# A change to a kernel

A Trainium2 kernel in raw Bass. Each change is traced through the code before it is run; then its result is given, and at the end why.

## The inputs

From the reference program:

~~~python
D_MODEL = 1024
BATCH = 1
SEQ = 512
DEPTH = 1
MEM_LEN = 256
A_HEADS = 8
A_HEAD_DIM = 64
A_WIDTH = A_HEADS * A_HEAD_DIM
MOBA_BLOCK = 256
MOBA_TOPK = 3
Q_BLOCK = 128
G_HEADS = 4
G_WIDTH = D_MODEL - A_WIDTH
G_HEAD_V = G_WIDTH // G_HEADS
G_KEY_WIDTH = G_WIDTH // 2
G_HEAD_K = G_KEY_WIDTH // G_HEADS
G_GATE_RANK = 16
G_GATE_NORM = 16.0
G_CHUNK = 64
MIX_WIDTH = A_WIDTH + G_WIDTH
IN_SPLITS = (A_WIDTH, A_WIDTH, A_WIDTH, G_KEY_WIDTH, G_KEY_WIDTH, G_WIDTH, G_GATE_RANK, G_WIDTH)
IN_COLS = 3 * A_WIDTH + 2 * G_KEY_WIDTH + G_WIDTH + G_GATE_RANK + G_WIDTH
X_HEADS = 4
X_HEAD_DIM = D_MODEL // X_HEADS
D_FF = 4 * D_MODEL
RP_BUCKETS = 32
RP_MAX_DIST = 128
EPS = 1e-6
GMLP_WIDTH = 512
GMLP_GROUPS = 4
GMLP_GROUP_DIM = GMLP_WIDTH // GMLP_GROUPS
CHUNK = 128
ATTN_PATTERNS = ((128, 1), (512, 4), (2048, 16))
N_ATTN_GROUPS = len(ATTN_PATTERNS)
HEADS_PER_GROUP = 4
HEAD_DIM = 128
ATTN_GROUP_WIDTH = HEADS_PER_GROUP * HEAD_DIM
ROPE_DIM = HEAD_DIM // 4
def setup_inputs(seed=0):
    out = dict(first_inputs(seed))
    for name, value in second_inputs(seed + 1).items():
        if name != "x":
            out[name + "_2"] = value
    return out
def setup_inputs(seed=0):
    import zlib
    import numpy as np
    out = dict(_drawn_inputs(seed))
    spreads = {}
    factors = {'norm_xattn': 8.0,
     'norm_mem': 6.001,
     'b_gate_2': 8.0,
     'ln_v_bias_2': 5.854,
     'norm_mlp': 3.855}
    for name, (base, spread) in spreads.items():
        noise = np.random.default_rng([zlib.crc32(name.encode()), seed]).standard_normal(out[name].shape)
        drawn = base * np.exp(spread * noise) if base else spread * noise
        out[name] = __import__('jax').numpy.asarray(drawn.astype(out[name].dtype))
    for name, factor in factors.items():
        out[name] = (out[name] * factor).astype(out[name].dtype)
    return out
~~~

## The kernel

This version passes the check below. Parts that the changes do not touch are left out, as marked.

~~~python
import math
from contextlib import ExitStack
from itertools import chain
import numpy as np
import concourse.bass as bass
from concourse import mybir
F32 = mybir.dt.float32
F32R = mybir.dt.float32r
I32 = mybir.dt.int32
ACT = mybir.ActivationFunctionType
ALU = mybir.AluOpType
AX = mybir.AxisListType
P = 128
T = 512
TT = T // P
D = 1024
KC = D // P
M = 256
# ... lines 19 to 23 left out
FF = 4096
# ... lines 25 to 27 left out
RADIUS = 64
# ... lines 29 to 33 left out
LEVELS = (64, 32, 16, 8, 4, 2, 1)
WORDS = 1024
# ... lines 36 to 44 left out
NCOLS = _at
# ... lines 46 to 50 left out
def stream_groups():
# ... lines 52 to 64 left out
    out += [("w_branch_a_2", 0, 512, 0, D), ("w_branch_b_2", 0, 512, 0, D)]
    out += [("w_out_2", 0, D, 512 * n, 512) for n in range(2)]
    out += mlp("w_up_2", "w_down_2")
    return out
GROUPS = stream_groups()
# ... lines 70 to 78 stand in the diff
class Step:
    def __init__(self, kind, banks, fill, *, n=0, h=0, p=None, out=None, major=None, src=None, dst=None, rows=KC,
                 half=0, first=False, splits=(), ready=None, bank=0, blk=0, mid=None,
                 after=None, tiles=TT, gains=(), chunks=(), row=None, row_n=0, qk_ready=None,
                 of=None, fused=(), units=(), tiles_free=(), held=None, roped=None, packed=None, rstd=None, xn=None, hi=None, xrows=None, smax=None, merged=None, nmax=None, part=None, sum_a=None, sq=None, nth=0, halved=False, mode=None, made=None, splits_lo=None, yg=None, banks_of=(0, TT), mean=None, sq_sum=None, last=False):
        self.kind, self.banks, self.fill = kind, banks, fill
        self.n, self.h, self.p = n, h, p
        self.out, self.major, self.src, self.dst = out, major, src, dst
        self.rows, self.half, self.bank, self.blk, self.mid = rows, half, bank, blk, mid
        self.first, self.splits = first, splits
        self.ready, self.qk_ready, self.after = ready, qk_ready, after
        self.tiles, self.gains, self.chunks, self.row, self.row_n = tiles, gains, chunks, row, row_n
        self.of = of
        self.fused = fused
        self.units, self.tiles_free, self.held = units, tiles_free, held
        self.roped, self.packed, self.rstd, self.xn, self.hi, self.xrows, self.smax, self.merged = (
            roped, packed, rstd, xn, hi, xrows, smax, merged)
        self.part, self.sum_a, self.sq = part, sum_a, sq
        self.nth, self.halved, self.mode, self.made = nth, halved, mode, made
        self.yg, self.banks_of = yg, banks_of
        self.last = last
# ... lines 100 to 102 left out
class Schedule:
# ... lines 104 to 108 left out
        self.n_units, self.slot, self.n_raw, self.n_down = 0, 0, 0, 0
# ... lines 110 to 122 left out
    def count(self, name, n):
        c = [self.counts.get(name, 0), 0]
        self.counts[name] = c[0] + n
        if self.body is not None:
            self.open.append((c, ("count", name)))
        return c
    def add(self, kind, banks=(), counts=(), **more):
        fields = dict(more)
        for name, n in dict(counts).items():
            fields[name] = self.count(name, n)
        st = Step(kind, list(banks), [self.fill(b) for b in banks], **fields)
        (self.items if self.body is None else self.body).append(st)
        return st
# ... lines 136 to 143 left out
        self.slot = (self.slot + 1) % 8
# ... lines 145 to 149 left out
        out, first = [], self.n_units
# ... lines 151 to 178 left out
        elif kind in UNITS:
# ... lines 180 to 183 left out
        self.before = (list(self.fills), dict(self.counts), self.group, self.n_units, self.n_raw, self.n_down)
# ... lines 185 to 205 left out
        for u, slot in zip(self.coming, self.again):
# ... lines 207 to 209 left out
        self.slot = (self.again[-1] + 1) % 8
# ... lines 211 to 216 left out
    def bank_steps(self, out, major, src, rows=KC, banks=4, halves=1, ready=None, blk=0, mid=None, dst=None, p=None,
# ... lines 218 to 225 left out
        steps = halves * banks
        free = [] if g == 0 else [(b, self.fills_of(b)) for b in ((3, 5) if pairs else (self.last_bank,))]
        for i in range(steps):
# ... lines 229 to 259 left out
            st = self.add("gemm", [bank], counts, out=out, major=major, src=src, rows=rows, half=half,
                          first=(b == 0), splits=splits, splits_lo=splits_lo, units=[self.placed(u) for u in self.mine],
                          ready=ready if i == (1 if pairs else steps - 1 if fused else 0) else None, bank=bank, nth=b, halved=halves_ready, blk=blk, mid=mid, dst=dst, p=p,
                          after=after, part=self.count("lo_a", 0))
# ... lines 264 to 288 left out
    def products(self, dst, first=False, last=False):
        g = self.group
        self.group += 1
        self.mine = self.coming
        self.coming = self.units_of(g + 1)
        if self.body is not None and self.group == self.before[2] + 4:
            for u, slot in zip(self.coming, self.again):
                u.slot = slot
        place = {u.slot: j for j, u in enumerate(self.mine)}
        ends = []
        squared = self.count("sq", 0)
        if last:
            sums, held = None, self.count("lo_a", 4)
            self.add("whole", held=held, sq=squared, dst="act")
        else:
# ... lines 304 to 310 stand in the diff
                after = place.get(u.slot, -1)
                if after + 1 == j:
                    splits.append(self.split_of(u, [ends[after]] if after >= 0 else [(3, self.fills_of(3))]))
            ends.append((bank + 1, self.cell(self.fills[bank + 1] + 1, ("bank", bank + 1))))
            yield self.add("product", banks, n=j, dst=dst, first=first, last=last, splits=splits,
                           units=[self.placed(self.mine[j])], held=held, of=ends, sum_a=sums, sq=squared)
        self.last_bank = bank + 1
def at(count, turn, plus=0):
    value, growth = count
    if turn is None or growth == 0:
        return value + plus
    assert value + plus > 0
    return turn * growth + (value + plus)
# ... lines 324 to 332 left out
def make_schedule():
# ... lines 334 to 336 left out
    def go(steps, n):
        for _ in range(n):
            next(steps, None)
# ... lines 340 to 344 left out
        st = s.add("scale", counts={"rstd": 1, "xn": 1}, src=src, n=tt)
# ... lines 346 to 350 left out
    def transposed(tiles, gains, dst, src, of=None):
        chunks = [4, 5, 6, 7, 0, 1, 2, 3] if src == "mix" else list(range(KC))
        st = s.add("turn", range(KC), {"hi": KC}, tiles=tiles, gains=gains, dst=dst, src=src, chunks=chunks,
                   ready=all_out() if src == "mix" else None, of=of)
        return [(chunks.index(c), st.fill[chunks.index(c)], 1) for c in range(KC)]
    def norm(gain, dst, tiles=TT, of=None):
# ... lines 357 to 360 left out
        sq = s.add("square", counts={"sq_sum": 1}, mode=mode, n=tt, half=half, row_n=row_n, made=made, ready=[(st.bank, st.fill[0], 1)])
# ... lines 362 to 366 left out
    def moments(mode, tt, yg=None):
        st = s.add("moments", (), {"rstd": 1}, mode=mode, n=tt, yg=yg, mean=s.added["mix" if mode == "mix" else (mode, tt)])
        s.rstd_at[mode, tt] = st.rstd[0]
    def apply(mode, tt, halves=(0, 1)):
        counts = {"final": {"xn": 1}, "mix": {"xrows": 2}, "last": {}}[mode]
        from_psum = mode == "mix"
        st = s.add("apply", (), counts, mode=mode, n=tt, chunks=halves, rstd=[s.rstd_at[mode, tt], 0],
                   made=None if from_psum else [s.gained[mode, tt], 0], ready=s.gained[mode, tt] if from_psum else None)
# ... lines 375 to 379 left out
        st = s.add("again", (), {"rstd": 1, "sq_sum": 2}, n=tt, xrows=s.applied[tt], mean=s.added["again", tt])
        s.rstd_at["again", tt] = st.rstd[0]
    def gain(tt):
        st = s.add("gain", (), {"xn": 2}, n=tt, rstd=[s.rstd_at["again", tt], 0])
# ... lines 384 to 386 left out
        st = s.add("turn2", (b, b + 1), mode=mode, n=tt, xn=s.scaled_at[tt])
        s.turned[tt] = st
        return filled_by(st)
    def turned(tt, sides=(0, 1), lowered_too=True):
# ... lines 391 to 394 left out
    def lowered(tt, sides=(0, 1)):
# ... lines 396 to 398 left out
        for tt in range(TT):
# ... lines 400 to 403 left out
    def all_out():
        return [(b, s.fills_of(b), 0) for b in range(8)]
    def filled_by(st):
        return [(b, f, 1) for b, f in zip(st.banks, st.fill)]
    def run_mlp(dst, after_last, last):
        def up(after=None):
            s.gemm("up", "T", "act", pairs=True, dst=dst, after=after)
        def down(first=False):
            for _ in s.products(dst, first):
                pass
        sums = s.count("sum_a", 4)
        s.add("parts", held=s.count("lo_a", 7), sum_a=sums, sq=s.count("sq", 0), dst=dst)
        up()
        down(first=True)
        up()
        down()
        s.begin_loop((CHUNKS - 4) // 2)
        for _ in range(2):
# ... lines 422 to 444 stand in the diff
    act_ready = norm("norm_mix", "act", of="opening")
# ... lines 446 to 450 left out
    steps = s.bank_steps("vg", "tok", "act")
# ... lines 452 to 454 left out
    last = len(LEVELS)
    s.levels = {last: s.add("level", SIDE, n=last, qk_ready=qk_ready)}
    go(steps, 4)
    steps = chain(s.bank_steps("rg", "tok", "act"), s.bank_steps("qa", "T", "act"), s.bank_steps("ka", "T", "act"),
                  s.bank_steps("va", "tok", "act", banks_at=(0, 1, 2, 0)))
# ... lines 460 to 471 left out
    for tt in range(MT):
# ... lines 473 to 486 left out
        st = s.add("mem_turn", banks, {"hi": len(chunks)}, chunks=chunks, xn=s.scaled)
# ... lines 488 to 498 left out
    steps = chain(s.bank_steps("kx", "T", "memT", ready=mem_ready, blk=0, banks_at=(0, 1, 0, 1)),
                  s.bank_steps("kx", "T", "memT", blk=1, banks_at=(0, 1, 0, 1)),
                  s.bank_steps("vx", "tok", "memT", banks=2, blk=0), s.bank_steps("vx", "tok", "memT", banks=2, blk=1))
# ... lines 502 to 530 left out
    st = s.add("og_turn", (4, 5, 6, 7), {"hi": 4})
# ... lines 532 to 538 left out
    steps = s.bank_steps("qx", "T", "act", ready=act_ready, blk=0)
# ... lines 540 to 543 left out
    steps = s.bank_steps("qx", "T", "act", blk=1)
# ... lines 545 to 554 left out
    xo = s.ahead(s.bank_steps("add", "tok", "mid", dst="x", blk=0, in_parts=True))
# ... lines 556 to 570 left out
    tile_by_tile(s.bank_steps("add", "tok", "mid", dst="x", blk=1), lambda tt: scale("x", tt, "evac"))
# ... lines 572 to 576 left out
        for dst in ("q", "k"):
            yield from s.bank_steps("rope", "T", "act", halved=halved if dst == "q" else None, of=of, dst=dst, p=p, after=roped[0])
            roped[0] = s.add("rope", counts={"roped": 1, "packed": 0}, dst=dst, p=p).roped
    def first_end(steps):
        turned_at = [None] * TT
        for tt in range(TT):
# ... lines 583 to 598 left out
        of = []
# ... lines 600 to 602 left out
        turned_at[3] = turn2("final", 3)
        turned(3)
        s.add("half", of=of, ready=[], banks_of=(3, 4))
        s.add("row2", counts={"rstd": 1, "xrows": TT}, made=[s.gained["final", 0], 0])
# ... lines 607 to 613 stand in the diff
        v_ready, mine = ready(), roped[0]
        qk_banks = lambda h: (4, 5) if p == 0 else (4 + h % 2,)
        t_banks = (4, 5) if p == 0 else (6,)
        steps = project(p + 1) if p + 1 < PATTERNS else s.bank_steps("v", "tok", "act")
# ... lines 618 to 641 left out
    steps = s.bank_steps("gate", "T", "act", blk=0)
    go(steps, 4)
    s.add("ybsum", ready=attended)
    steps = s.bank_steps("gate", "T", "act", blk=1)
# ... lines 646 to 658 left out
    first = list(s.bank_steps("mix", "tok", "act", ready=merged_ready, blk=0))
    guard("mix", ("sq_mix", first[-1].yg), (4, 8), EPS)
    steps, turned_at = s.bank_steps("mix", "tok", "act", blk=1), []
    for tt in range(TT):
        st = next(steps)
# ... lines 664 to 679 left out
    of = []
    s.add("half", of=of, ready=turned_at[0] + turned_at[1], banks_of=(0, 2))
# ... lines 682 to 688 stand in the diff
            square("last", tt, 0, next(steps), 5)
            if tt >= 1:
                apply("last", tt - 1, (0,) if tt == TT - 1 else (0, 1))
            if tt == TT - 1:
                guard(("last", tt), ("sq_sum", s.first_half), (4 + tt, 5 + tt), EPS)
            square("last", tt, 1, next(steps), 5)
            if tt == TT - 1:
                apply("last", tt - 1, (1,))
# ... lines 697 to 703 stand in the diff
    with ExitStack() as ctx:
        def sem(name):
            return ctx.enter_context(nc.semaphore(name))
        slab_bytes = 212800 + 8 * 1024
        base = -(-nc.sbuf_base // 64) * 64
        ctx.enter_context(nc.sbuf_tensor("slab", [P, slab_bytes], mybir.dt.uint8, align_bytes=64))
        top = [0]
        KB = 1024
        region = {}
# ... lines 713 to 717 left out
        def place(name, where, shape, dtype=F32, skip=0):
            return nc.alloc_sbuf_tensor_at(name, [P] + shape, dtype, offset=base + region[where] + skip)
# ... lines 720 to 722 left out
        w_hi = place("w_hi", "whi", [8, WORDS], F32R)
        w_lo = place("w_lo", "wlo", [8, WORDS], F32R)
        act_hi = place("act_hi", "act", [KC, T], F32R)
        act_lo = place("act_lo", "act", [KC, T], F32R, 16 * KB)
# ... lines 727 to 730 left out
        def const(name, shape, dtype=F32, rows=P):
            n = int(np.prod(shape)) * 4
            t = nc.alloc_sbuf_tensor_at(name, [rows] + shape, dtype, offset=base + region["const"] + cat[0])
# ... lines 734 to 737 left out
        cols = const("cols", [NCOLS])
# ... lines 739 to 743 left out
        phase = cat[0]
# ... lines 745 to 808 left out
        sq = place("sq", "v", [4, T])
        s1, s2, s3, s4 = (place(name, "u", [2, 2 * P], skip=2 * n * KB) for n, name in enumerate(("s1", "s2", "s3", "s4")))
        a_hi = place("a_hi", "mid", [7, 2, 2 * P], F32R)
        a_lo = place("a_lo", "mid", [7, 2, 2 * P], F32R, 14 * KB)
        t2 = place("t2", "mid", [WORDS], skip=28 * KB)
# ... lines 814 to 825 stand in the diff
        qk_b = {"q": [slot(f"q_b{p}", (6, 1, 6)[p], [B_HEADS, T]) for p in range(PATTERNS)],
# ... lines 827 to 841 left out
        h_tok = place("h_tok", "mid", [TT, D])
        waste = place("waste", "mid", [2, D], skip=16 * KB)
        gained = {"final": y, "mix": h_tok, "last": h_tok}
        psum = ctx.enter_context(nc.psum_tensor("banks", [P, 8, 512], F32))
# ... lines 846 to 852 stand in the diff
        raw_in = [sem(f"raw_in{n}") for n in range(RAW)]
# ... lines 854 to 856 left out
        hi_made = sem("hi_made")
# ... lines 858 to 866 stand in the diff
        xn_made = sem("xn_made")
# ... lines 868 to 892 left out
        stored = sem("stored")
# ... lines 894 to 916 left out
        def wait_ready(eng, ready, turn):
            for b, count, plus in ready:
                wait(eng, bank_free[b], at(count, turn, plus))
# ... lines 920 to 938 left out
        def block_sums(eng, st, turn):
            eng.wait_ge(sq_made, at(st.sq, turn))
            wait(eng, lo_a, at(st.held, turn))
            eng.tensor_tensor(s1[:], sq[:, 0:2, low_], sq[:, 2:4, low_], ALU.add).then_inc(sum_a, 1)
            eng.wait_ge(sum_a, at(st.sum_a, turn, 1))
            eng.tensor_tensor(s3[:], sq[:, 0:2, top_], sq[:, 0:2, low_], ALU.subtract).then_inc(sum_a, 1)
            eng.tensor_tensor(s2[:], s1[:], sq[:, 0:2, top_], ALU.subtract).then_inc(sum_a, 1)
            eng.wait_ge(sum_a, at(st.sum_a, turn, 3))
            eng.tensor_tensor(s4[:], sq[:, 2:4, top_], s2[:], ALU.subtract).then_inc(sum_a, 1)
# ... lines 948 to 956 stand in the diff
            if st.out == "kx":
# ... lines 958 to 977 left out
        def _(sp):
# ... lines 979 to 985 left out
            def load(kind, slot, tile, free, turn):
                wait(sp, lo_w, at(free, turn))
                t = at(tile, turn)
                src = a["weights"][t] if isinstance(t, int) else a["weights"][bass.ds(t, 1)].rearrange("o p w -> p (o w)")
# ... lines 990 to 1015 left out
            for tt in range(TT):
# ... lines 1017 to 1030 stand in the diff
                    pe.matmul(psum[:, 7, :], g_both[:, 0, :], g_both[:, 4:8, :].rearrange("q c r -> q (c r)"), start=True, stop=True)
            def begin(bank, count, turn):
                wait(pe, bank_free[bank], at(count, turn))
# ... lines 1034 to 1059 left out
            def contract(st, k, tile, tokens=None):
                slot = st.units[tile][1]
                b, n = st.bank, st.nth
# ... lines 1063 to 1071 stand in the diff
                    act = (act_hi[:, k, :], act_lo[:, k, :])
                w = [x_[:, slot, (k % 2) * 512:(k % 2) * 512 + 512] for x_ in (w_hi, w_lo)]
                start, stop = k == 0, k == st.rows - 1
                if st.major == "T":
                    lhs, wide = [x_[:, n * P:n * P + P] for x_ in w], M if st.src == "memT" else T
# ... lines 1077 to 1084 stand in the diff
                    act = [x_[:, n * P:n * P + P] for x_ in act]
                return product(psum[:, b, :], act, w, start, stop)
# ... lines 1087 to 1110 left out
            def handle(st, turn):
# ... lines 1112 to 1116 left out
                elif k == "half":
                    first, end = st.banks_of
                    half_of(st.of[first:end], 0, st.ready, turn)
                elif k == "turn2":
                    src = h_tok if st.mode == "final" else y
# ... lines 1122 to 1128 left out
                elif k == "product":
                    unit, slot = st.units[0]
                    pe.wait_ge(lo_w, at(unit, turn, 1))
                    pe.wait_ge(lo_a, at(st.held, turn, st.n - 6))
                    for t, b in enumerate(st.banks):
# ... lines 1134 to 1140 stand in the diff
                    for n, tt in [(n, tt) for tt in range(st.tiles) for n in in_turn(tt)]:
                        if st.of == "opening" and n == 0:
# ... lines 1143 to 1148 left out
                        if n == 0 and st.of in (None, "opening"):
                            pe.wait_ge(xn_made, at(st.src, turn, tt + 1))
# ... lines 1151 to 1382 left out
        def _(act):
            step = [0]
            def then(ins):
                step[0] += 1
                ins.then_inc(act_step, 1)
                act.wait_ge(act_step, step[0])
# ... lines 1389 to 1463 left out
            def handle(st, turn):
# ... lines 1465 to 1474 left out
                elif k == "product":
# ... lines 1476 to 1478 left out
                    act.wait_ge(sq_made, at(st.sq, turn))
                    for j in (st.n - 1, st.n) if st.n == 6 else (st.n - 1,):
                        if j >= 0:
                            b, count = st.of[j]
                            act.wait_ge(bank_done[b], at(count, turn))
                            part_hi(st, j, turn)
# ... lines 1485 to 1495 stand in the diff
                    act.wait_ge(sq_made, at(st.sq, turn))
                    for j in range(7):
                        part_hi(st, j, turn)
                elif k == "scale_rms":
                    src, junk = (mem, memn) if st.src == "mem" else (x, y)
# ... lines 1501 to 1513 left out
                elif k == "square":
                    tt, part = st.n, slice(512 * st.half, 512 * st.half + 512)
                    halves = [sumsq[:, 4 + tt:5 + tt], sumsq[:, 8 + tt:9 + tt]]
# ... lines 1517 to 1526 left out
                elif k == "moments":
# ... lines 1528 to 1532 left out
                    first = one(sumsq, 4)
                    if st.mode == "final":
                        first = one(sumsq, 12)
# ... lines 1536 to 1686 left out
        def _(dve):
            step = [0]
            def then(ins):
                step[0] += 1
                ins.then_inc(dve_step, 1)
                dve.wait_ge(dve_step, step[0])
            def split(st, turn):
                for n, slot, kind, raw, load, free in st.splits_lo:
# ... lines 1695 to 1733 stand in the diff
                if plain is not None and not plain[3]:
                    filled()
                    dve.tensor_scalar(plain[0], plain[1], plain[2], None, ALU.mult).then_inc(bank_free[b], 1)
                elif st.out == "vx":
                    part = slice(512 * st.blk, 512 * st.blk + 512)
                    dve.wait_ge(hi_made, at(st.hi, turn, 1))
                    dve.tensor_tensor(vx_lo[:, b, part], psum[:, b, :], vx_hi[:, b, part], ALU.subtract).then_inc(bank_free[b], 1)
                elif st.out == "rg":
                    dve.wait_ge(sig_made, b + 1)
                    dve.tensor_tensor(sg[:, b, :], psum[:, b, :], sg[:, b, :], ALU.mult).then_inc(bank_free[b], 1)
                elif st.out == "add":
                    filled()
                    dst = {"x": x, "y": y}[st.dst]
# ... lines 1747 to 1758 stand in the diff
                    dve.tensor_tensor(sq[:, b, :], sq[:, b, :], sq[:, b, :], ALU.mult).then_inc(sq_made, 1)
                    if st.nth == TT - 1:
# ... lines 1761 to 1764 left out
                elif st.out == "mix":
                    dve.wait_ge(row_in, 16 * 4)
                    dve.wait_ge(sq_mix, at(st.yg, turn, 1))
                    cols_of = slice(512 * st.blk, 512 * st.blk + 512)
                    dve.tensor_tensor(h_tok[:, st.nth, cols_of], psum[:, b, :], row[:, cols_of], ALU.mult).then_inc(bank_free[b], 1)
# ... lines 1770 to 1773 left out
                elif st.out == "merge":
# ... lines 1775 to 1779 left out
                    if (st.half, b) == (1, TT - 1):
                        dve.wait_ge(hi_made, at(st.hi, turn, 1))
                        dve.tensor_tensor(act_lo[:, 4 + b, :], ga, act_hi[:, 4 + b, :], ALU.subtract).then_inc(bank_free[b], 1)
            def handle(st, turn):
                k = st.kind
                if k == "start":
                    split(st, turn)
                    if st.n == 1:
                        dve.wait_ge(glr_hi, 2)
                        for n in range(2):
                            hi, lo = (slice(k * G_RANK, k * G_RANK + G_RANK) for k in (2 * n, 2 * n + 1))
                            dve.tensor_tensor(g_both[:, :, lo], g_raw[:], g_both[:, :, hi], ALU.subtract).then_inc(glr_lo, 1)
                elif k == "gemm":
# ... lines 1793 to 1811 stand in the diff
                    split(st, turn)
                elif k == "parts":
# ... lines 1814 to 1821 stand in the diff
                    dve.wait_ge(rstd_made, at(st.rstd, turn, 1))
                    dve.tensor_scalar(dst[:, tt, :], src[:, tt, :], rstd[:, tt:tt + 1], None, ALU.mult).then_inc(xn_made, 1)
                elif k == "square" and st.half == 0 and (st.mode, st.n) == ("last", TT - 1):
# ... lines 1825 to 1827 left out
                    dve.tensor_tensor(h_tok[:, st.n, 0:512], y[:, st.n, 0:512], row[:, 0:512], ALU.mult).then_inc(xg_first, 1)
                elif k == "square" and st.half == 1:
                    wait_ready(dve, st.ready, turn)
                    dve.wait_ge(row_in, 16 * st.row_n)
                    src = x if st.mode == "final" else y
                    dve.tensor_tensor(gained[st.mode][:, st.n, 512:D], src[:, st.n, 512:D], row[:, 512:D], ALU.mult).then_inc(xg_last, 1)
                    dve.wait_ge(xg_last, at(st.made, turn, 1))
                elif k == "apply":
                    tt, xg = st.n, gained[st.mode]
# ... lines 1837 to 1842 left out
                    if st.mode == "final":
                        dve.wait_ge(row2_in, 16)
                        dve.scalar_tensor_tensor(h_tok[:, tt, :], xg[:, tt, :], r, row2[:], ALU.mult, ALU.mult).then_inc(xn_made, 1)
                    elif st.mode == "mix":
                        dve.wait_ge(x_rows, TT)
                        for half in range(2):
                            part = slice(512 * half, 512 * half + 512)
                            dve.scalar_tensor_tensor(x[:, tt, part], xg[:, tt, part], r, x[:, tt, part], ALU.mult, ALU.add
# ... lines 1851 to 1860 stand in the diff
                    dve.wait_ge({"sq_sum": sq_sum, "sq_mix": sq_mix}[signal], at(count, turn, 1))
# ... lines 1862 to 2132 left out
        def _(pool):
# ... lines 2134 to 2144 left out
            def handle(st, turn):
                k = st.kind
                if k == "tsum":
                    if st.ready is not None:
                        wait_ready(pool, st.ready, turn)
                    first = [4 * c for c in st.held]
# ... lines 2151 to 2155 left out
                    pool.wait_ge(sum_w, at(first, turn, 1))
                    pool.tensor_tensor(t2[:], w_down[:, 3, :], t1[:], ALU.subtract).then_inc(sum_w, 1)
                    pool.tensor_tensor(w_down[:, 1, :], w_down[:, 3, :], w_down[:, 1, :], ALU.subtract).then_inc(sum_w, 1)
                    pool.wait_ge(down_in[2], at(landed_at, turn, 16))
                    pool.wait_ge(sum_w, at(first, turn, 2))
                    pool.tensor_tensor(t4[:], w_down[:, 2, :], t2[:], ALU.subtract).then_inc(sum_w, 1)
                elif k == "sums":
                    block_sums(pool, st, turn)
                elif k == "product" and not st.last:
                    for j in (st.n - 1, st.n) if st.n == 6 else (st.n - 1,):
# ... lines 2166 to 2180 stand in the diff
                        pool.wait_ge(hi_made, at(st.hi, turn, 1))
                        pool.tensor_tensor(act_lo[:, 4 * st.half + b, :], gate[st.half][:, b, :], act_hi[:, 4 * st.half + b, :],
                                           ALU.subtract).then_inc(bank_free[b], 1)
# ... lines 2184 to 2211 left out
                elif k == "load2":
# ... lines 2213 to 2215 left out
                    pool.dma_start(sine[:], a["sine"]).then_inc(b2_in, 16)
                    pool.dma_start(band[:], a["band"]).then_inc(b2_in, 16)
# ... lines 2218 to 2234 stand in the diff
                    if st.n == TT - 1 and st.mode != "last":
                        if st.mode == "mix":
# ... lines 2237 to 2260 left out
                elif k == "stats":
                    wait_ready(pool, st.ready, turn)
                    src, dst = mden[:, st.p].rearrange("q t h s -> q t (h s)"), stat_dram[st.p]
                    if st.p == 0:
                        pool.dma_start(dst.rearrange("(t q) v -> q t v", t=TT), src).then_inc(stat_out, 16)
                    else:
                        pool.dma_start(dst.rearrange("(m r) v -> m r v", r=4), src).then_inc(stat_out, 16)
                elif k == "joint":
# ... lines 2269 to 2271 left out
                    pool.dma_start(share_dram.rearrange("p (q v) -> q p v", q=P), share[:].rearrange("q p t h -> q p (t h)")).then_inc(share_out, 16)
                    pool.wait_ge(share_out, 16)
# ... lines 2274 to 2291 stand in the diff
                c_, e_, l_ = view(cum[:]), view(ex_g[:]), view(lev[n % 2][:])
# ... lines 2293 to 2297 left out
                pool.tensor_tensor(e_[:, :, 0, :], ref, c_[:, :, 0, :], ALU.subtract).then_inc(lev_diff, 1)
                pool.tensor_tensor(e_[:, :, 1, :], c_[:, :, 1, :], ref, ALU.subtract).then_inc(lev_diff, 1)
                if n >= 2:
                    for b, count in zip(s.levels[n - 2].banks, s.levels[n - 2].fill):
                        pool.wait_ge(bank_done[b], at(count, None, 1))
# ... lines 2303 to 2319 left out
    half = ROPE_DIM // 2
# ... lines 2321 to 2338 left out
    for name, r0, rows, c0, n in GROUPS:
# ... lines 2340 to 2348 left out
    up = inputs["w_gate_up"][0]
# ... lines 2350 to 2367 left out
~~~

## The check

Each version is built for the chip and then run in the instruction-level simulator with its race detector on. The run must end, and the outputs must be finite and agree with the reference within bounds. A version can fail by a data race, a semaphore race, a deadlock, NaN or inf, wrong values, a read of memory that it has not written, or a refusal by the build. The simulator fills memory that was never written with NaN and refuses most reads of bytes that still belong to an earlier tile.

## Change 1, to the kernel above

~~~diff
--- before.py
+++ after.py
@@ -70,9 +70,11 @@
 RAW = 2
 def seven(g):
     name, row0 = GROUPS[g][:2]
-    return row0 < {"w_down": FF - 2 * T, "w_down_2": FF - T}.get(name, 0)
+    return row0 < {"w_down": FF - T, "w_down_2": FF - T}.get(name, 0)
 UNITS = ("b11", "b21", "t2", "t1", "t3", "b22", "t4")
-INTO = ("q1", (0, 0), "q6", "q5", "q7", (0, 1), (1, 0))
+INTO = ((0, 0), (0, 0), (0, 1), (1, 1), (1, 1), (0, 1), (1, 0))
+OPENS = (0, 2, 3, 6)
+GOES_ON = (2, 4, 5, 6)
 class Unit:
     def __init__(self, n, slot, source, load):
         self.n, self.slot, self.source, self.load = n, slot, source, load
@@ -304,7 +306,7 @@
             sums = self.add("sums", counts={"sum_a": 4}, sq=squared, held=self.count("lo_a", 0)).sum_a
             held = self.count("lo_a", 7)
         for j in range(7):
-            bank = (4, 6, 0, 2, 4, 6, 2)[j] if last else 4 + 2 * (j % 2)
+            bank = 4 + 2 * (j % 2)
             banks = (bank, bank + 1)
             splits = []
             for u in self.coming:
@@ -422,23 +424,11 @@
             up()
             down()
         s.end_loop()
-        if dst == "x":
-            s.add("whole", held=s.count("lo_a", 1), sq=s.count("sq", 0), dst="parts")
-            up(after="fold")
-            after_last()
-            steps = s.bank_steps("add", "tok", "parts", rows=4, halves=2, dst=dst)
-            go(steps, 1)
-            s.add("whole", held=s.count("lo_a", 4), sq=s.count("sq", 0), dst="act")
-            go(steps, 16)
-            last(s.bank_steps("add", "tok", "act", rows=4, halves=2, dst=dst, by_tile=True))
-        else:
-            up()
-            for st in s.products(dst, last=True):
-                taken = filled_by(st)
-                if st.n == 0:
-                    s.add("unpark", ready=taken, dst=dst)
-                s.add("fold", n=st.n, ready=taken, dst=dst)
-            last(s.bank_steps("add", "tok", "act", rows=4, halves=2, dst=dst, by_tile=True))
+        up()
+        for st in s.products(dst, last=True):
+            pass
+        after_last(filled_by(st))
+        last(s.bank_steps("add", "tok", "act", rows=4, halves=2, dst=dst, by_tile=True))
     for tt in range(TT):
         scale("x", tt, "x")
     s.add("start", n=0, splits=[s.split_of(u, []) for u in s.coming[0:1]])
@@ -607,7 +597,7 @@
         s.project0 = project(0, turned_at[2] + turned_at[3], of)
         go(s.project0, 4)
     s.gemm("up", "T", "act", ready=act_ready, pairs=True)
-    run_mlp("x", lambda: s.add("load2", ready=all_out()), first_end)
+    run_mlp("x", lambda taken: s.add("load2", ready=taken), first_end)
     go(s.project0, 16)
     for p in range(PATTERNS):
         s.gemm("v2", "tok", "act", p=p)
@@ -682,7 +672,6 @@
     turned_at.append(turn2("mix", 3))
     turned(3)
     s.add("half", of=of, ready=[], banks_of=(2, 4))
-    s.add("park", ready=all_out()[4:])
     s.gemm("up", "T", "act", pairs=True, halved=turned_at[2] + turned_at[3], of=of)
     def second_end(steps):
         for tt in range(TT):
@@ -697,7 +686,7 @@
             moments("last", tt)
         next(steps, None)
         apply("last", 3)
-    run_mlp("y", lambda: None, second_end)
+    run_mlp("y", lambda taken: None, second_end)
     return s
 def two_blocks(nc, a, out):
     s = make_schedule()
@@ -814,12 +803,9 @@
         t1 = place("t1", "more", [WORDS])
         t4 = place("t4", "more", [WORDS], skip=4 * KB)
         w_down = nc.alloc_sbuf_tensor_at("w_down", [P, 4, WORDS], F32, offset=base + region["const"] + phase)
-        x_late = nc.alloc_sbuf_tensor_at("x_late", [P, TT, D], F32, offset=base + region["const"] + phase)
         top_, low_ = slice(0, 2 * P), slice(2 * P, T)
         parts = (sq[:, 0:2, top_], sq[:, 2:4, top_], s2[:], s1[:], s3[:], s4[:], sq[:, 2:4, low_])
         part_sums = (0, 0, 3, 1, 2, 4, 0)
-        sums = {dst: place(f"sums_{dst}", where, [4, 2, 512]) for dst, where in (("x", "y"), ("y", "x"))}
-        sums_of = {dst: {f"q{n}": sums[dst][:, k] for k, n in enumerate((1, 6, 5, 7))} for dst in "xy"}
         slot = lambda name, n, shape, skip=0: place(name, *(("y", shape, F32, 8 * KB * n + skip) if n < 2 else
                                                            ("uv"[n - 2], shape, F32, skip) if n < 4 else
                                                            ("mid", shape, F32, 8 * KB * (n - 4) + skip)))
@@ -846,7 +832,6 @@
         bias_dram = nc.dram_tensor("bias_dram", [A_HEADS, REL], F32).ap()
         skew_dram = nc.dram_tensor("skew_dram", [A_HEADS, P, REL], F32).ap()
         stat_dram = nc.dram_tensor("stat_dram", [PATTERNS, T, B_HEADS * 2], F32).ap()
-        x_dram = nc.dram_tensor("x_dram", [P, TT * D], F32).ap()
         share_dram = nc.dram_tensor("share_dram", [PATTERNS, T * B_HEADS], F32).ap()
         bank_done = [sem(f"bank_done{b}") for b in range(8)]
         bank_free = [sem(f"bank_free{b}") for b in range(8)]
@@ -858,9 +843,6 @@
         down_in = [sem(f"down_in{n}") for n in range(4)]
         sum_w = sem("sum_w")
         tile_done = sem("tile_done")
-        fold_made, parked, x_again = sem("fold_made"), sem("parked"), sem("x_again")
-        fold_in = {name: sem(f"fold_{name}") for name in ("x11", "x22_q5", "x22")}
-        q7_made = sem("q7_made")
         sq_made = sem("sq_made")
         hi_a, lo_a, sum_a = sem("hi_a"), sem("lo_a"), sem("sum_a")
         rstd_made = sem("rstd_made")
@@ -948,9 +930,6 @@
         def part_lo(eng, st, j, turn):
             eng.wait_ge(hi_a, at(st.held, turn, j + 1))
             eng.tensor_tensor(a_lo[:, j], parts[j], a_hi[:, j], ALU.subtract).then_inc(lo_a, 1)
-        def quarters(dst):
-            rows_of = {"x": x, "y": y}[dst]
-            return [rows_of[:, 2 * rows:2 * rows + 2, 512 * cols_:512 * cols_ + 512] for rows in range(2) for cols_ in range(2)]
         def copies_of(st):
             b, half = st.nth, st.half
             full = psum[:, st.bank, :]
@@ -1017,14 +996,14 @@
                 for half in range(2):
                     cols_of = slice(512 * half, 512 * half + 512)
                     sp.wait_ge(out_made, 2 * tt + half + 1)
-                    sp.dma_start(out[P * tt:P * tt + P, cols_of], x_late[:, tt, cols_of]).then_inc(stored, 16)
+                    sp.dma_start(out[P * tt:P * tt + P, cols_of], x[:, tt, cols_of]).then_inc(stored, 16)
             sp.wait_ge(stored, 16 * 2 * TT)
         @block.tensor
         def _(pe):
-            def product(out_ap, lhs, rhs, start, stop):
-                pe.matmul(out_ap, lhs[0], rhs[0], start=start, stop=False)
-                pe.matmul(out_ap, lhs[0], rhs[1], start=False, stop=False)
-                return pe.matmul(out_ap, lhs[1], rhs[0], start=False, stop=stop)
+            def product(out_ap, lhs, rhs, start, stop, goes_on=False):
+                pe.matmul(out_ap, lhs[0], rhs[0], start=start, stop=False, skip_group_check=goes_on)
+                pe.matmul(out_ap, lhs[0], rhs[1], start=False, stop=False, skip_group_check=goes_on)
+                return pe.matmul(out_ap, lhs[1], rhs[0], start=False, stop=stop, skip_group_check=goes_on)
             def warm(n):
                 pe.wait_ge(pad_made, 2)
                 for _ in range(n):
@@ -1063,9 +1042,6 @@
                 if st.src == "mid":
                     m = k // 4 if st.mid is None else st.mid
                     act = (mid_hi[m][:, k % 4, :], mid_lo[m][:, k % 4, :])
-                elif st.src == "parts":
-                    m = ((0, 1), (2, 6))[n // 2][k // 2]
-                    act = [x_[:, m, k % 2, n % 2 * P:n % 2 * P + P] for x_ in (a_hi, a_lo)]
                 elif st.src == "memT":
                     act = (mem_hi[:, k, :], mem_lo[:, k, :])
                 else:
@@ -1077,8 +1053,6 @@
                     if tokens is not None:
                         return product(psum[:, b, tokens], lhs, [x_[:, tokens] for x_ in act], start, stop)
                     return product(psum[:, b, 0:wide], lhs, act, start, stop)
-                if st.src == "parts":
-                    return product(psum[:, b, :], act, w, start, stop)
                 if st.out == "v2" and st.p > 0:
                     act = [x_.rearrange("q (m r) -> q r m", r=4)[:, n, :] for x_ in act]
                 else:
@@ -1134,7 +1108,8 @@
                         begin(b, st.fill[t], turn)
                         for c in range(2):
                             mm = product(psum[:, b, :], [x_[:, st.n, c, t * P:t * P + P] for x_ in (a_hi, a_lo)],
-                                         [x_[:, slot, c * 512:c * 512 + 512] for x_ in (w_hi, w_lo)], c == 0, c == 1)
+                                         [x_[:, slot, c * 512:c * 512 + 512] for x_ in (w_hi, w_lo)],
+                                         c == 0 and st.n not in GOES_ON, c == 1, goes_on=True)
                         mm.then_inc(bank_done[b], 1)
                 elif k == "turn":
                     in_turn = lambda tt: (0, 1, 2, 4, 5, 6, 7, 3) if tt == 0 else range(KC)
@@ -1485,11 +1460,8 @@
                 elif k == "whole":
                     act.wait_ge(sq_made, at(st.sq, turn))
                     act.wait_ge(lo_a, at(st.held, turn))
-                    if st.dst == "parts":
-                        act.activation(a_hi[:, 2], sq[:, 0:2, low_], ACT.Copy).then_inc(hi_a, 1)
-                    else:
-                        for c in range(4):
-                            act.activation(act_hi[:, c, :], sq[:, c, :], ACT.Copy).then_inc(hi_a, 1)
+                    for c in range(4):
+                        act.activation(act_hi[:, c, :], sq[:, c, :], ACT.Copy).then_inc(hi_a, 1)
                 elif k == "split":
                     split(st, turn)
                 elif k == "parts":
@@ -1695,39 +1667,10 @@
                     split_waits(dve, free, turn)
                     dve.wait_ge(hi_w, at(n, turn, 1))
                     dve.tensor_tensor(w_lo[:, slot, :], landed(kind, raw), w_hi[:, slot, :], ALU.subtract).then_inc(lo_w, 1)
-            def fold(st):
-                q, (x11, x12, x21, x22) = sums_of[st.dst], quarters(st.dst)
-                if st.n > 0:
-                    wait_ready(dve, st.ready, None)
-                if st.n == 2:
-                    then(dve.tensor_tensor(q["q6"], q["q6"], q["q1"], ALU.add))
-                elif st.n == 4:
-                    dve.tensor_tensor(q["q7"], q["q7"], q["q6"], ALU.add).then_inc(q7_made, 1)
-                    dve.wait_ge(q7_made, 1)
-                elif st.n == 5:
-                    then(dve.tensor_tensor(x12, x12, q["q6"], ALU.add))
-                    then(dve.tensor_tensor(x12, x12, q["q5"], ALU.add))
-            def fold_late(dst):
-                x21 = quarters(dst)[2]
-                then(dve.tensor_tensor(x21, x21, sums_of[dst]["q7"], ALU.add))
-            def fold_x(st):
-                q = sums_of[st.dst]
-                x11, x12, x21, x22 = quarters(st.dst)
-                dve.tensor_tensor(x11, x11, q["q1"], ALU.add)
-                then(dve.tensor_tensor(q["q6"], q["q6"], q["q1"], ALU.add))
-                dve.tensor_tensor(x12, x12, q["q6"], ALU.add)
-                then(dve.tensor_tensor(q["q7"], q["q7"], q["q6"], ALU.add))
-                then(dve.tensor_tensor(x21, x21, q["q7"], ALU.add))
-                then(dve.tensor_tensor(q["q7"], q["q7"], q["q5"], ALU.add))
-                dve.tensor_tensor(x22, x22, q["q7"], ALU.add)
-                dve.tensor_tensor(x12, x12, q["q5"], ALU.add).then_inc(fold_made, 1)
-                dve.wait_ge(fold_made, 1)
             def gemm(st, turn):
                 late = st.out == "merge" or st.out == "up" and st.nth == TT - 1
                 if not late:
                     split(st, turn)
-                if st.after == "fold" and st.bank == 0:
-                    fold_x(st)
                 b = st.bank
                 filled = lambda: wait(dve, bank_done[b], at(st.fill[0], turn, 1))
                 plain = copies_of(st)
@@ -1747,12 +1690,7 @@
                     col0 = 512 * (st.half if st.rows == 4 else st.blk)
                     if st.after == "x_back":
                         dve.wait_ge(x_back[st.nth], 16)
-                    if st.rows == 4 and st.dst == "y":
-                        for name in {(0, 0): ("x11",), (2, 1): ("x22_q5", "x22")}.get((st.nth, st.half), ()):
-                            dve.wait_ge(fold_in[name], 16)
                     part = dst[:, st.nth, col0:col0 + 512]
-                    if st.rows == 4 and st.dst == "y" and (st.nth, st.half) == (2, 0):
-                        fold_late(st.dst)
                     dve.tensor_tensor(part, psum[:, b, :], part, ALU.add).then_inc(bank_free[b], 1)
                 elif st.out == "up":
                     dve.wait_ge(bank_free[b], at(st.fill[0], turn, 1))
@@ -1793,19 +1731,13 @@
                     gemm(st, turn)
                 elif k == "split":
                     split(st, turn)
-                elif k == "fold":
-                    fold(st)
                 elif k == "product":
                     dst = {"x": x, "y": y}[st.dst]
                     for t, b in enumerate(st.banks):
                         dve.wait_ge(bank_done[b], at(st.fill[t], turn, 1))
-                        kept = INTO[st.n] in sums_of[st.dst]
-                        if kept:
-                            part = sums_of[st.dst][INTO[st.n]][:, t, :]
-                        else:
-                            rows, cols = INTO[st.n]
-                            part = dst[:, 2 * rows + t, 512 * cols:512 * cols + 512]
-                        if st.first and (kept or st.dst == "y"):
+                        rows, cols = INTO[st.n]
+                        part = dst[:, 2 * rows + t, 512 * cols:512 * cols + 512]
+                        if st.first and st.dst == "y" and st.n in OPENS:
                             dve.tensor_copy(part, psum[:, b, :]).then_inc(bank_free[b], 1)
                         else:
                             dve.tensor_tensor(part, psum[:, b, :], part, ALU.add).then_inc(bank_free[b], 1)
@@ -1814,8 +1746,6 @@
                     block_sums(dve, st, turn)
                     for j in range(7):
                         part_lo(dve, st, j, turn)
-                    if st.dst == "y":
-                        dve.wait_ge(parked, 16)
                 elif k == "scale":
                     src, dst = (mem, memn) if st.src == "mem" else (x, y)
                     tt = st.n
@@ -1851,10 +1781,9 @@
                                                      ).then_inc(x_rows, 1)
                         dve.wait_ge(x_rows, at(st.xrows, turn, 2))
                     else:
-                        dve.wait_ge(x_again, 16)
                         for half in st.chunks:
                             part = slice(512 * half, 512 * half + 512)
-                            dve.scalar_tensor_tensor(x_late[:, tt, part], xg[:, tt, part], r, x_late[:, tt, part], ALU.mult, ALU.add
+                            dve.scalar_tensor_tensor(x[:, tt, part], xg[:, tt, part], r, x[:, tt, part], ALU.mult, ALU.add
                                                      ).then_inc(out_made, 1)
                 elif k == "guard":
                     signal, count = st.made
@@ -2166,15 +2095,9 @@
                         if j >= 0:
                             part_lo(pool, st, j, turn)
                 elif k == "whole":
-                    pool.wait_ge(hi_a, at(st.held, turn, 1))
-                    if st.dst == "parts":
-                        pool.tensor_tensor(a_lo[:, 2], sq[:, 0:2, low_], a_hi[:, 2], ALU.subtract).then_inc(lo_a, 1)
-                    else:
-                        for c in range(4):
-                            pool.wait_ge(hi_a, at(st.held, turn, c + 1))
-                            pool.tensor_tensor(act_lo[:, c, :], sq[:, c, :], act_hi[:, c, :], ALU.subtract).then_inc(lo_a, 1)
-                elif k == "fold":
-                    fold_by_dma(st)
+                    for c in range(4):
+                        pool.wait_ge(hi_a, at(st.held, turn, c + 1))
+                        pool.tensor_tensor(act_lo[:, c, :], sq[:, c, :], act_hi[:, c, :], ALU.subtract).then_inc(lo_a, 1)
                 elif k == "gemm":
                     if st.out == "merge" and (st.half, st.bank) != (1, TT - 1):
                         b = st.bank
@@ -2218,17 +2141,9 @@
                     pool.dma_start(own[:], a["own"]).then_inc(b2_in, 16)
                     pool.dma_start(ws_t[:], a["w_spatial_t"]).then_inc(ws_in, 16)
                     pool.dma_start(bs_row[:].rearrange("q g t -> q (g t)"), a["b_spatial_2"].partition_broadcast(P)).then_inc(ws_in, 16)
-                elif k == "park":
-                    wait_ready(pool, st.ready, turn)
-                    pool.dma_start(x_dram, x[:].rearrange("q t d -> q (t d)")).then_inc(parked, 16)
-                elif k == "unpark" and st.dst == "y":
-                    wait_ready(pool, st.ready, turn)
-                    pool.dma_start(x_late[:].rearrange("q t d -> q (t d)"), x_dram).then_inc(x_again, 16)
                 elif k == "square" and st.half == 0 and (st.mode, st.n) != ("last", TT - 1):
                     wait_ready(pool, st.ready, turn)
                     pool.wait_ge(row_in, 16 * st.row_n)
-                    if st.mode == "final":
-                        pool.wait_ge(fold_made, 1)
                     src = x if st.mode == "final" else y
                     pool.tensor_tensor(gained[st.mode][:, st.n, 0:512], src[:, st.n, 0:512], row[:, 0:512], ALU.mult).then_inc(xg_first, 1)
                 elif k == "apply":
@@ -2274,18 +2189,6 @@
                     wait_ready(pool, st.ready, turn)
                     for p in range(PATTERNS):
                         pool.dma_start(wide[p][:].rearrange("q t h -> q (t h)"), share_dram[p].partition_broadcast(P)).then_inc(wide_in[p], 16)
-            def fold_by_dma(st):
-                q, (x11, x12, x21, x22) = sums_of[st.dst], quarters(st.dst)
-                if st.n in (1, 3):
-                    wait_ready(pool, st.ready, None)
-                if st.n == 1:
-                    pool.dma_start(x11, q["q1"], accum_op=ALU.add).then_inc(fold_in["x11"], 16)
-                elif st.n == 3:
-                    pool.dma_start(x22, q["q5"]).then_inc(fold_in["x22_q5"], 16)
-                elif st.n == 4:
-                    pool.wait_ge(q7_made, 1)
-                    pool.wait_ge(fold_in["x22_q5"], 16)
-                    pool.dma_start(x22, q["q7"], accum_op=ALU.add).then_inc(fold_in["x22"], 16)
             def level(n, st):
                 size = LEVELS[n]
                 view = lambda ap: ap.rearrange("q c (b s l) -> q (c b) s l", s=2, l=size)
~~~

### Trace

1. Hunks in order.
 - `seven`: "w_down" limit `FF - 2 * T` becomes `FF - T`. `INTO` becomes seven quarter targets. `OPENS` and `GOES_ON` are new.
 - `products`: the last group uses banks 4,5 and 6,7 alternately, like the others.
 - `run_mlp`: one tail for both blocks. "park", "unpark" and "fold" steps go.
 - `load2` gets `ready=taken`; x_late, sums, x_dram and the semaphores fold_made, parked, x_again, fold_in, q7_made go.
 - SP stores from `x`. `product` on PE takes `goes_on`, passed as `skip_group_check`; products 2, 4, 5, 6 do not start.
 - The "parts" operand paths in contract and "whole" go.
 - DVE: fold, fold_late and fold_x go; "product" writes quarters of x or y directly; the last "apply" writes `x`.
 - Pool: fold_by_dma, park and unpark go, as does the fold_made wait before "square".

2. Is the algebra right? The parts are A11, A12, s2, s1, s3, s4, A22, against b11, b21, t2, t1, t3, b22, t4. Bank 4 holds P1, then P1+P6 after product 2, then plus s3·t3 after product 4, then plus A22·t4 after product 6. Bank 6 holds P2, restarts at product 3 with s1·t1, and after product 5 holds s1·t1 + s4·b22. Targets: (0,0) gets P1+P2. (0,1) gets P1+P6 and then s1·t1+s4·b22. (1,1) gets s1·t1 and then P1+P6+s3·t3. (1,0) gets P1+P6+s3·t3+A22·t4, with t4 = `w_down[:, 2] - t2`. These are the four Winograd results, so the values are as intended.

3. Does PSUM accumulate as needed? For product 0, c = 0 has start=True over bank 4, 512 columns, 128 partitions, so bits are cleared and then set. Product 2 has start=False at c = 0 and c = 1 and adds. By the Trainium skill's PSUM page, vector reads leave the bits alone. Between product 0 and product 6 the generators run with `pass`, so no gemm fills banks 4 to 7. `begin(b, st.fill[t], turn)` makes PE wait for the previous fill's bank_free, so product 2 writes bank 4 only after DVE has read product 0. No bank conflict arises. Whether `skip_group_check` is accepted depends on the builder; nothing printed argues against it.

4. Chunk count: one `down(first=True)`, one `down()`, a loop of (8-4)/2 = 2 turns with two each, and one last: 1+1+4+1 = 7. The eighth chunk goes through "add" with rows=4. `seven` true for row0 < 3584 gives 7 groups, for both MLPs.

5. lo_a in the last group: "whole" takes the base count with 4 to come. PE waits `at(st.held, turn, st.n - 6)`: base-6 for product 0, base for product 6. The earlier seven parts bring lo_a to base. The wait can be met, and "whole" precedes the products on ACT and Pool, so no cycle shows.

6. Opening values: for y, products 0, 2, 3, 6 copy into (0,0), (0,1), (1,1), (1,0), and 1, 4, 5 add. Each quarter is written before it is read. For x the residual is already there, and every product adds. No unwritten read follows.

7. Removed waits. `parked` protected x while sums_y lay in it; those sums are gone. `x_again` covered x_late, also gone. `fold_made` let Pool read x(0,0) after the fold; now Pool's `wait_ready(pool, st.ready, turn)` waits for the "add" evacuation of that tile. load2 formerly ran while a_hi part 2, sq and act were still needed; it now waits for product 6's evacuation, when the part tiles and w_down have been consumed. Its full destination list is left out.

8. What did the removed `then(...)` calls order on DVE? In the old fold, `x12 += q6` and `x12 += q5` were each followed by a wait on dve_step. The old `INTO` never had two neighbouring products with one target. The new one has (0,0) at 0 and 1, and (1,1) at 3 and 4.

9. Run products 0 and 1. Product 0, t=0: DVE waits bank_done[4], writes dst[:, 0, 0:512] and increments bank_free[4]. At t=1 it waits bank_done[5], writes dst[:, 1, 0:512] and increments bank_free[5]. Then `split(st, turn)` runs. Product 1, t=0: DVE waits bank_done[6] and issues `tensor_tensor(part, psum[:, b, :], part, ALU.add)`, reading dst[:, 0, 0:512]. Does anything prove product 0's write complete? bank_done[6] comes from PE's product 1, which waited for the previous fill of bank 6 (bank_free[6]), for lo_a of parts made in an earlier step, and for lo_w of a unit split earlier. None includes bank_free[4] or bank_free[5] of product 0.

10. Could the intervening split close it? Its visible waits are `split_waits(dve, free, turn)`, where for product 0 free is bank 3's earlier fill, and hi_w from ACT. The printed ACT product lines wait on sq_made and bank_done; the ACT split itself is left out. No visible wait there refers to bank_free of product 0. PE first waits for bank_free[4] of product 0 at product 2, which comes after product 1 in PE order.

11. Does queue order suffice? The Trainium skill's Vector engine page says the drain between consecutive vector instructions does not make a same-engine read after write safe, and that a semaphore is wanted; it also measures one intervening op as removing the stale read. The t=1 instruction does lie between, so silicon may read correctly, but that is not an ordering a detector must credit. The code itself waits between dependent DVE instructions in other places: `then`, `sum_a` in block_sums, `xg_last`.

12. The same gap recurs from 3 to 4. Product 3 writes (1,1) from bank 6; product 4 reads it after bank_done[4], whose PE fill waited for product 2's bank_free[4], earlier than product 3. From 2 to 5 for (0,1): DVE's product 4 wait on bank_done[4] follows PE's wait on product 2's bank_free[4], so that pair closes. From 5 to the first tile's "add" half 1 is less certain, since the by_tile order and banks are left out.

13. Weighing: algebra, PSUM flags, counts and buffer lifetimes hold. What remains is the unsynchronised read-modify-write of x(0,0) by product 1 after product 0, present in the very first group on every schedule. The values would probably still be right, so the forecast is a data race reported on x, with a pass possible if the detector accepts DVE queue order.

Verdict before the run: it fails with a data race (chance of passing: 39 in 100).

### Result

The version failed with a data race.

~~~text
RaceCondition: Single-core race (core 0)
READ(x_tok_49) without proper synchronization with prior op WRITE(x_tok_49) which is DVE instruction #391, but this READ is only synchronized with DVE instructions through #381.
Prior Instruction I-11889 : DVE TensorTensor wait:S[bank_done4]>=27 out=[dt.float32@x_tok_49_set:[[4096, 128], [1, 512]]] in=[dt.float32@banks_set+2048:[[4096, 128], [1, 512]], dt.float32@x_tok_49_set:[[4096, 128], [1, 512]]] op=AluOpType.add  update:S[bank_free4]++1
Current Instruction I-11896 : DVE TensorTensor wait:S[bank_done6]>=26 out=[dt.float32@x_tok_49_set:[[4096, 128], [1, 512]]] in=[dt.float32@banks_set+3072:[[4096, 128], [1, 512]], dt.float32@x_tok_49_set:[[4096, 128], [1, 512]]] op=AluOpType.add  update:S[bank_free6]++1
~~~

## Trying a fix

Step 9 found it: product 0's `x` write is I-11889 (`bank_done4` >= 27, DVE #391); product 1's read, I-11896, waits only for `bank_done6` >= 26 and is ordered through #381. DVE must await each product's `bank_free`; this also covers products 3 to 4 and later adds.

~~~diff
--- before.py
+++ after.py
@@ -1742,4 +1742,6 @@
                         else:
                             dve.tensor_tensor(part, psum[:, b, :], part, ALU.add).then_inc(bank_free[b], 1)
+                    for t, b in enumerate(st.banks):
+                        dve.wait_ge(bank_free[b], at(st.fill[t], turn, 1))
                     split(st, turn)
                 elif k == "parts":
~~~

Both writes of a product complete before DVE goes on, so products 1, 4 and 5 and the "add" steps read settled quarters. Each wait counts the increments just issued; later ones follow it, so no deadlock or semaphore race should arise, and no semaphore or memory is added. The main risk is a fault the first one hid: the destinations of `load2`, the continued PSUM groups, or left-out uses of x and y. A pass is likelier than not. Chance of passing: 80 in 100.

The patched version passed the check.

The run confirms that the waits on `bank_free` close the race and that no second fault that the check sees hid behind it; the patched version was not run on a chip. It adds more order than needed: "DVE must await each product's `bank_free`" is too wide. Only products 0 and 3 have a neighbour on the same target. The writes of products 1, 2 and 4 are already ordered before the next use of their quarters, because PE waits for their `bank_free` before it fills the same banks for products 3, 4 and 6, and DVE waits for those fills. Whether the waits after products 5 and 6 are needed for the "add" steps rests on lines left out.

## Why change 1 failed

The deciding rule, from the message and the Trainium skill's Vector engine page, is that DVE program order alone does not order a read after a write. In the passing kernel the targets protected this pair: product 0 went to `"q1"`, product 1 to `(0, 0)`, and `fold_x` joined them later. That page also measured that one intervening DVE op removes the stale read; the chip would probably be unharmed; not run.

The trace in hindsight. The forecast was right, by the right cause, and step 9, which decided it, holds.

The result settles step 11's doubt whether the detector credits DVE queue order: it does not, even with an instruction between. Step 12's second pair, products 3 and 4 on `(1, 1)`, is not named by the message; the patched version waits there too, so no run tested that pair alone.

Step 10 rested on the left-out ACT split, and the message agrees with its conclusion. Step 12's doubt about the tail "add" rested on left-out order; the patched version waits after products 5 and 6, so whether the pair was already ordered stays open. Step 3's doubt about `skip_group_check` is settled: the patched version builds, and its values agree with the reference.

To carry over. When accumulation targets are merged so that a later DVE instruction reads SBUF bytes that an earlier one wrote, find a wait between them, direct or through another engine, that leaves DVE synchronized with its own instructions through the first one, or an explicit drain. A wait for the second one's PSUM bank supplies it only if the matmul that filled that bank was itself ordered after the first one's completion.
